# A change to a kernel

A Trainium2 kernel in Tile. Each change is traced through the code before it is run; then its result is given, and at the end why.

## The inputs

From the reference program:

~~~python
D_MODEL = 2048
BATCH = 1
SEQ = 256
DEPTH = 1
N_BRANCH = 4
BRANCH_WIDTH = 512
EPS = 1e-6
N_MOD = 6
DA_HEADS = 4
DA_QK_DIM = 64
DA_V_DIM = 128
Q_BLOCK = 128
N_BUCKETS = 32
MAX_DISTANCE = 128
ML_HEADS = 4
ML_DIM = 128
ML_CONV = 4
GLA_HEADS = 4
GLA_DK = 64
GLA_DV = 128
GLA_RANK = 16
GLA_TAU = 16.0
CHUNK = 64
S5_CH = 16
S5_GROUPS = BRANCH_WIDTH // S5_CH
S5_STATE = 64
FFN_HIDDEN = -(-(8 * D_MODEL) // (3 * 256)) * 256
DA_QK_W = DA_HEADS * 2 * DA_QK_DIM
DA_V_W = DA_HEADS * DA_V_DIM
ML_W = ML_HEADS * ML_DIM
GLA_K_W = GLA_HEADS * GLA_DK
GLA_V_W = GLA_HEADS * GLA_DV
IN_SPLITS = (DA_QK_W, DA_QK_W, DA_V_W,
             ML_W, ML_W, ML_W, ML_W, ML_HEADS, ML_HEADS,
             GLA_K_W, GLA_K_W, GLA_V_W, GLA_V_W, GLA_RANK,
             BRANCH_WIDTH)
IN_WIDTH = sum(IN_SPLITS)
kernel_name = 'hybrid_gated_parallel_mixer_trunk'
~~~

The reference program's inputs, by name, type and shape:

~~~text
x: float32 [1, 256, 2048]
c: float32 [1, 2048]
ada_w: float32 [1, 2048, 12288]
ada_b: float32 [1, 12288]
norm_g: float32 [1, 4, 2048]
w_in: float32 [1, 2048, 5656]
rel_bias: float32 [32, 4]
diff_lambda: float32 [1, 4, 64]
ml_conv: float32 [1, 4, 1024]
ml_gate_b: float32 [1, 2, 4]
gla_wa2: float32 [1, 16, 256]
gla_ba: float32 [1, 256]
s5_a_re: float32 [1, 32, 64]
s5_a_im: float32 [1, 32, 64]
s5_log_dt: float32 [1, 32]
s5_b_re: float32 [1, 32, 64, 16]
s5_b_im: float32 [1, 32, 64, 16]
s5_c_re: float32 [1, 32, 16, 64]
s5_c_im: float32 [1, 32, 16, 64]
s5_d: float32 [1, 32, 16]
s5_glu_w: float32 [1, 512, 512]
s5_glu_b: float32 [1, 512]
w_branch: float32 [1, 4, 512, 2048]
w_gate: float32 [1, 4, 2048, 2048]
b_gate: float32 [1, 4, 2048]
w_out: float32 [1, 2048, 2048]
ffn_w_in: float32 [1, 2048, 11264]
ffn_w_out: float32 [1, 5632, 2048]
~~~

## The kernel

This version passes the check below.

~~~python
import math
from contextlib import ExitStack
import numpy as np
import concourse.bass as bass
import concourse.tile as tile
from concourse import mybir
from concourse._compat import with_exitstack
F32 = mybir.dt.float32
F32R = mybir.dt.float32r
I32 = mybir.dt.int32
AF = mybir.ActivationFunctionType
ALU = mybir.AluOpType
AX = mybir.AxisListType
PSUM = bass.MemoryType.PSUM
DRAM = bass.MemoryType.DRAM
P = 128
SEQ = 256
D = 2048
NK = D // P
HID = 5632
NJ = HID // P
EPS = 1e-6
LAM_INIT = 0.8 - 0.6 * math.exp(-0.3 * 0)
ROUNDS = (4, 4, 4, 4)
CH = 1024
NB = 4
NR = 3
NF4 = 15
NA = 4
NPRE = 1
AR = (0.5, 0.5, 0.5, 0.5)
AB = 1
NATIVE = ()
S5R = (0.67, 0.67, 0.67, 0.67)
NLEAD = 4
GROUPS = ("gl_r", "gl_v", "da_q", "da_k", "da_v", "s5_u", "ml_q", "ml_k", "ml_v", "ml_o", "gl_qk")
TOKEN_MAJOR = ("da_v", "ml_v", "ml_o", "gl_v", "gl_r")
NEG = -1.0e30
MAGIC = 12582912.0
TWO_PI = 2.0 * math.pi
PI_LO = 3.1415925
VP = {}
_o = 0
for _n, _w in (("ada_b", 96), ("norm_g", 64), ("b_gate", 64), ("glu_b", 4), ("s5_d", 4), ("gla_ba", 2),
               ("conv", 32), ("a_re", 16), ("a_im", 16), ("log_dt", 16), ("ml_gb", 2)):
    VP[_n] = (_o, _o + _w)
    _o += _w
VPW = _o
@with_exitstack
def trunk(ctx: ExitStack, tc: tile.TileContext, A: dict, out: bass.AP, dbg=None):
    nc = tc.nc
    ve, se, te, sy = nc.vector, nc.scalar, nc.tensor, nc.sync
    def tt(o, a, b, op):
        return ve.tensor_tensor(out=o, in0=a, in1=b, op=op)
    def ts(o, a, s1, s2, op0, op1=None):
        if op1 is None:
            return ve.tensor_scalar(out=o, in0=a, scalar1=s1, scalar2=None, op0=op0)
        return ve.tensor_scalar(out=o, in0=a, scalar1=s1, scalar2=s2, op0=op0, op1=op1)
    def stt(o, a, s, b, op0, op1, accum=None):
        return ve.scalar_tensor_tensor(out=o, in0=a, scalar=s, in1=b, op0=op0, op1=op1, accum_out=accum)
    def act(o, i, f, bias=None, scale=None, accum=None):
        kw = {}
        if bias is not None:
            kw["bias"] = bias
        if scale is not None:
            kw["scale"] = scale
        if accum is not None:
            kw["accum_out"] = accum
        return se.activation(out=o, in_=i, func=f, **kw)
    def mm(o, l, r, start, stop):
        return te.matmul(o, lhsT=l, rhs=r, start=start, stop=stop, skip_group_check=True)
    def tap(name, ap):
        if dbg is not None and name in dbg:
            sy.dma_start(dbg[name], ap)
    MUL, ADD, SUB, MAX, MIN = ALU.mult, ALU.add, ALU.subtract, ALU.max, ALU.min
    cp = ctx.enter_context(tc.tile_pool(name="cp", bufs=1))
    ring = ctx.enter_context(tc.tile_pool(name="ring", bufs=1))
    hxp = ctx.enter_context(tc.tile_pool(name="hxp", bufs=NK))
    pmm = ctx.enter_context(tc.tile_pool(name="pmm", bufs=4, space=PSUM))
    pmx = ctx.enter_context(tc.tile_pool(name="pmx", bufs=2, space=PSUM))
    ps5 = ctx.enter_context(tc.tile_pool(name="ps5", bufs=1, space=PSUM))
    def mmtile():
        return pmm.tile([P, 512], F32, name="mmt", tag="mmt")
    def mxtile():
        return pmx.tile([P, 512], F32, name="mxt", tag="mxt")
    early = [None]
    def load(src, ada=False):
        if ada and early[0] is not None:
            raw = early[0].tile([P, 2048], F32, name="raw0", tag="raw0", bufs=NA)
        else:
            raw = ring.tile([P, 2048], F32, name="raw", tag="raw", bufs=NR)
        w = src.shape[-1]
        sy.dma_start(raw[:, :w], src)
        return raw[:, :w]
    def split(raw, pool=None, nb=NB):
        pool = pool or ring
        parts = []
        for h in range(0, raw.shape[-1], CH):
            s = raw[:, h : min(h + CH, raw.shape[-1])]
            n = s.shape[-1]
            hi = pool.tile([P, CH], F32R, name="whi", tag="whi", bufs=nb)
            lo = pool.tile([P, CH], F32R, name="wlo", tag="wlo", bufs=nb)
            se.copy(hi[:, :n], s)
            tt(lo[:, :n], s, hi[:, :n].bitcast(F32), SUB)
            parts.append((hi, lo))
        def get(off, width):
            hi, lo = parts[off // CH]
            o = off % CH
            return hi[:, o : o + width], lo[:, o : o + width]
        return get
    def weights(src, pool=None, nb=NB):
        return split(load(src), pool, nb)
    cb = cp.tile([P, D], F32, name="cb")
    vp = cp.tile([P, VPW], F32, name="vp")
    ones = cp.tile([P, P], F32, name="ones")
    ve.memset(ones, 1.0)
    epst = cp.tile([P, 1], F32, name="epst")
    ve.memset(epst, EPS)
    def V(name):
        a, b = VP[name]
        return vp[:, a:b]
    mixers = ExitStack()
    f4 = mixers.enter_context(tc.tile_pool(name="f4", bufs=NF4))
    first = ExitStack()
    fp = first.enter_context(tc.tile_pool(name="fp", bufs=1))
    early[0] = fp
    def f4t(name):
        return f4.tile([P, 4, 256], F32, name=name, tag="f4")
    for q in range(2):
        t = f4t("crow").rearrange("p a b -> p (a b)")
        sy.dma_start(t[0:1, :], A["c_row"][:, q * 1024 : q * 1024 + 1024])
        for b in range(2):
            ps = mmtile()
            mm(ps, ones[0:1, :], t[0:1, b * 512 : b * 512 + 512], True, True)
            c = q * 1024 + b * 512
            act(cb[:, c : c + 512], ps, AF.Silu)
    ada = cp.tile([P, 96], F32, name="ada")
    def ada_tile(v, j):
        raw = load(A["ada"][v, j], ada=True)
        col = ada[:, v * 16 + j : v * 16 + j + 1]
        stt(raw, raw, 1.0, cb, MUL, MUL, accum=col)
        if v > 1 and j == 15:
            tt(ada[:, v * 16 : v * 16 + 16], ada[:, v * 16 : v * 16 + 16], vp[:, v * 16 : v * 16 + 16], ADD)
    for j in range(NPRE):
        ada_tile(0, j)
        ada_tile(1, j)
    sy.dma_start(vp, A["vp"])
    xq = []
    for q in range(4):
        t = f4t(f"xT{q}")
        sy.dma_start(t, A["xT"][:, 4 * q : 4 * q + 4, :])
        xq.append(t)
    pss = mxtile()
    for q in range(4):
        sq = f4t("sq")
        act(sq, xq[q], AF.Square)
        for k in range(4):
            mm(pss[:, :256], ones, sq[:, k, :], q == 0 and k == 0, q == 3 and k == 3)
    rb = fp.tile([P, 256], F32, name="rb")
    act(rb, pss[:, :256], AF.Sqrt, bias=epst, scale=1.0 / D)
    ve.reciprocal(out=rb, in_=rb)
    amul = cp.tile([P, 32], F32, name="amul")
    hx = []
    def chunks():
        for j in range(NK):
            for v in range(2):
                if j >= NPRE:
                    ada_tile(v, j)
                    yield
            x = xq[j // 4][:, j % 4, :]
            tt(ada[:, j : 32 : 16], ada[:, j : 32 : 16], vp[:, j : 32 : 16], ADD)
            t = hxp.tile([P, 512], F32R, name="hx", tag="hx")
            a = amul[:, j : j + 1]
            stt(a, ada[:, 16 + j : 17 + j], 1.0, vp[:, 96 + j : 97 + j], ADD, MUL)
            stt(x, x, a, rb, MUL, MUL)
            act(x, x, AF.Identity, bias=ada[:, j : j + 1])
            se.copy(t[:, 0:256], x)
            tt(t[:, 256:512], x, t[:, 0:256].bitcast(F32), SUB)
            hx.append(t)
            yield
    chunk_steps = chunks()
    def mm3(o, whl, xhl, start, stop):
        wh, wl = whl
        mm(o, wh, xhl[:, 0:256], start, False)
        mm(o, wh, xhl[:, 256:512], False, False)
        mm(o, wl, xhl[:, 0:256], False, stop)
    def mm3t(o, whl, xhl, tok, start, stop):
        wh, wl = whl
        xh = xhl[:, tok * P : tok * P + P]
        xl = xhl[:, 256 + tok * P : 256 + tok * P + P]
        mm(o, xh, wh, start, False)
        mm(o, xh, wl, False, False)
        mm(o, xl, wh, False, stop)
    proj = {}
    held = {"gl_r": [mxtile(), mxtile()],
            "gl_v": [ps5.tile([P, 512], F32, name="hs0", tag="ys"), ps5.tile([P, 512], F32, name="hs1", tag="bu")]}
    small = cp.tile([P, 256], F32, name="small")
    def group_mm(gname, banks, get, ks, f, l):
        for b in range(2):
            if gname in TOKEN_MAJOR:
                for i, (o, k) in enumerate(ks):
                    mm3t(banks[b], get(o * 512, 512), hx[k], b, f and i == 0, l and i == len(ks) - 1)
            else:
                for n in range(2):
                    for i, (o, k) in enumerate(ks):
                        mm3(banks[b][:, n * 256 : n * 256 + 256], get(o * 512 + (2 * b + n) * P, P),
                            hx[k], f and n == 0 and i == 0, l and i == len(ks) - 1)
    def group_out(gname, banks, first):
        if first:
            proj[gname] = f4t(gname)
        flat = proj[gname].rearrange("p a b -> p (a b)")
        for b in range(2):
            dst = flat[:, b * 512 : b * 512 + 512]
            if first:
                se.copy(dst, banks[b])
            else:
                tt(dst, banks[b], dst, ADD)
    def need(j):
        while len(hx) <= j:
            next(chunk_steps)
    k0 = 0
    for r, kr in enumerate(ROUNDS):
        last = r == len(ROUNDS) - 1
        ahead = 0 if last else 3 * ROUNDS[r + 1]
        rest = GROUPS
        if r == 0:
            lead, rest = GROUPS[:NLEAD], GROUPS[NLEAD:]
            lb = {g: held[g] if g in held else [mmtile(), mmtile()] for g in lead}
            for ka in range(0, kr, 2):
                kb = min(ka + 2, kr)
                need(kb - 1)
                for g, gname in enumerate(lead):
                    get = weights(A["w_in0"][g][:, ka * 512 : kb * 512])
                    group_mm(gname, lb[gname], get, [(k - ka, k) for k in range(ka, kb)], ka == 0, kb == kr)
            for gname in lead:
                if gname not in held:
                    group_out(gname, lb[gname], True)
        need(k0 + kr - 1)
        for i, gname in enumerate(rest):
            g = GROUPS.index(gname)
            gets = [weights(A[f"w_in{r}"][g][:, c : min(c + 2048, kr * 512)]) for c in range(0, kr * 512, 2048)]
            def get(off, width):
                return gets[off // 2048](off % 2048, width)
            keep = gname in held
            banks = held[gname] if keep else [mmtile(), mmtile()]
            group_mm(gname, banks, get, [(k, k0 + k) for k in range(kr)], r == 0 or not keep, True)
            if not keep or last:
                group_out(gname, banks, r == 0 or keep)
            for _ in range(ahead * (i + 1) // len(rest) - ahead * i // len(rest)):
                next(chunk_steps)
        get = weights(A[f"w_sm{r}"])
        bank = mmtile()
        for k in range(kr):
            mm3(bank[:, :256], get(k * P, P), hx[k0 + k], k == 0, k == kr - 1)
        if r == 0:
            se.copy(small, bank[:, :256])
        else:
            tt(small, bank[:, :256], small, ADD)
        k0 += kr
    for n in GROUPS:
        tap(n, proj[n])
    tap("small", small)
    tap("ada", ada)
    first.close()
    early[0] = None
    mt = mixers.enter_context(tc.tile_pool(name="mt", bufs=2, reuse_waits="tile"))
    def A1(shape, name):
        return mt.tile(shape, F32, name=name, tag="A1", bufs=6)
    def A2(shape, name):
        return mt.tile(shape, F32, name=name, tag="A2", bufs=5)
    ident = cp.tile([P, P], F32, name="ident")
    sy.dma_start(ident, A["ident"])
    tri = mt.tile([P, P], F32, name="tri", tag="tri", bufs=1)
    sy.dma_start(tri, A["tri"])
    biasT = f4t("biasT")
    nlam = mt.tile([P, 1], F32, name="nlam", tag="nlam", bufs=1)
    dpool = mixers.enter_context(tc.tile_pool(name="dpool", bufs=1, space=DRAM))
    otag = {}
    def otile(i, h):
        t = mt.tile([P, 256], F32, name=f"o{i}{h}", tag="o", bufs=8)
        otag[i, h] = t
        return t
    def put_o(i, src):
        for h in range(4):
            ps = mxtile()
            for tb in range(2):
                te.transpose(ps[:, tb * P : tb * P + P], src[:, tb, h * P : h * P + P], ident)
            se.copy(otile(i, h), ps[:, 0:256])
            yield
    def rms_scale(ss, n, c):
        act(ss, ss, AF.Sqrt, bias=epst[: ss.shape[0]], scale=1.0 / n)
        ve.reciprocal(out=ss, in_=ss)
        if c != 1.0:
            ts(ss, ss, c, None, MUL)
    def mixer_da():
        oh = A2([33, 384], "oh")
        sy.dma_start(oh, A["onehot"])
        rl = mt.tile([33, 4], F32, name="rl", tag="rl", bufs=1)
        sy.dma_start(rl, A["relb"])
        flip = A1([P, P], "flip")
        sy.dma_start(flip, A["flip"])
        dl = A1([P, 256], "dl")
        sy.dma_start(dl, A["dlam"].broadcast_to([P, 256]))
        ps = mxtile()
        mm(ps[:4, :384], rl, oh, True, True)
        srow = A2([4, 384], "srow")
        se.copy(srow, ps[:4, :384])
        sd = dpool.tile([4, 384], F32, name="sd")
        sy.dma_start(sd, srow)
        hank = f4t("hank")
        src = bass.AP(tensor=sd.tensor, offset=sd.offset, ap=[[1, P], [384, 4], [1, 256]])
        sy.dma_start(hank, src)
        yield
        for hp in range(2):
            ps = mxtile()
            for n in range(2):
                mm(ps[:, n * 256 : n * 256 + 256], flip, hank[:, 2 * hp + n, :], n == 0, True)
            se.copy(biasT[:, 2 * hp : 2 * hp + 2, :].rearrange("p a b -> p (a b)"), ps)
        dv = dl.rearrange("p (a b d) -> p a b d", a=2, b=2)
        pr = A1([P, 2, 64], "pr")
        tt(pr, dv[:, :, 0, :], dv[:, :, 1, :], MUL)
        d2 = mt.tile([P, 2], F32, name="d2", tag="d2", bufs=1)
        ve.tensor_reduce(out=d2, in_=pr, axis=AX.X, op=ADD)
        act(d2, d2, AF.Exp)
        tt(nlam, d2[:, 1:2], d2[:, 0:1], SUB)
        ts(nlam, nlam, LAM_INIT, None, SUB)
        tap("biasT", biasT)
        yield
        q, k, v = proj["da_q"], proj["da_k"], proj["da_v"].rearrange("p a b -> p (a b)").rearrange(
            "p (t f) -> p t f", t=2)
        ob = f4t("oda").rearrange("p a b -> p (a b)").rearrange("p (t f) -> p t f", t=2)
        ss = mt.tile([P, 8], F32, name="ssa", tag="ssa", bufs=1)
        for h in range(4):
            L = [A2([P, 384], "lg") for _ in range(2)]
            st = mt.tile([P, 12], F32, name="st", tag="st")
            for m in range(2):
                ps = mxtile()
                pr = slice(m * 64, m * 64 + 64)
                mm(ps[:, 0:P], q[pr, h, 0:P], k[pr, h, 0:P], True, True)
                mm(ps[:, P:384], q[pr, h, P:256], k[pr, h, :], False, True)
                stt(L[m][:, 0:P], ps[:, 0:P], 0.125, biasT[:, h, P:256], MUL, ADD)
                stt(L[m][:, P:384], ps[:, P:384], 0.125, biasT[:, h, :], MUL, ADD)
            yield
            for tb, js in ((0, slice(0, P)), (1, slice(P, 384))):
                for m in range(2):
                    c = 2 * tb + m
                    ve.tensor_reduce(out=st[:, c : c + 1], in_=L[m][:, js], axis=AX.X, op=MAX, negate=True)
                    act(L[m][:, js], L[m][:, js], AF.Exp, bias=st[:, c : c + 1], accum=st[:, 4 + c : 5 + c])
            ve.reciprocal(out=st[:, 8:12], in_=st[:, 4:8])
            ts(st[:, 9:12:2], st[:, 9:12:2], nlam, None, MUL)
            yield
            for tb in range(2):
                J = P * (tb + 1)
                js = slice(0, P) if tb == 0 else slice(P, 384)
                c = 8 + 2 * tb
                ts(L[0][:, js], L[0][:, js], st[:, c : c + 1], None, MUL)
                stt(L[0][:, js], L[1][:, js], st[:, c + 1 : c + 2], L[0][:, js], MUL, ADD)
                pt = mxtile()
                for jb in range(tb + 1):
                    te.transpose(pt[:, jb * P : jb * P + P], L[0][:, (tb + jb) * P : (tb + jb) * P + P], ident)
                pT = A1([P, 256], "pT")
                se.copy(pT[:, :J], pt[:, :J])
                yield
                po = mxtile()
                for jb in range(tb + 1):
                    mm(po[:, :P], pT[:, jb * P : jb * P + P], v[:, jb, h * P : h * P + P], jb == 0, jb == tb)
                o = ob[:, tb, h * P : h * P + P]
                se.copy(o, po[:, :P])
                junk = A1([P, P], "jk")
                act(junk, o, AF.Square, accum=ss[:, tb * 4 + h : tb * 4 + h + 1])
            yield
        rms_scale(ss, P, 1.0 - LAM_INIT)
        o8 = ob.rearrange("p t (h e) -> p (t h) e", h=4)
        tt(o8, o8, ss.unsqueeze(2).broadcast_to([P, 8, P]), MUL)
        tap("o_a", ob)
        yield
        yield from put_o(0, ob)
    def log_sigmoid(z, e):
        act(e, z, AF.Abs)
        act(e, e, AF.Exp, scale=-1.0)
        act(e, e, AF.Ln, bias=1.0)
        stt(z, z, 0.0, e, MIN, SUB)
    def mixer_ml():
        sel = A2([4, 4, P], "sel")
        sy.dma_start(sel, A["sel"])
        qc, kc = f4t("mlqc"), f4t("mlkc")
        for src, dst, t0 in ((proj["ml_q"], qc, 0), (proj["ml_k"], kc, 4)):
            for j in range(4):
                w = V("conv")[:, (t0 + j) * 4 : (t0 + j) * 4 + 4]
                act(dst[:, j, :], src[:, j, :], AF.Copy, scale=w[:, 3:4])
                for s in (1, 2, 3):
                    stt(dst[:, j, s:], src[:, j, : 256 - s], w[:, 3 - s : 4 - s], dst[:, j, s:], MUL, ADD)
                yield
            act(dst, dst, AF.Silu)
            yield
        so = proj["ml_o"]
        act(so, so, AF.Sigmoid)
        ps = mxtile()
        mm(ps[:4, 0:256], ident[:, 0:4], small, True, True)
        mm(ps[:4, 256:512], ident[:, 4:8], small, False, True)
        gb = V("ml_gb")
        u = A1([4, 256], "mlu")
        lf = A1([4, 256], "mlf")
        act(u, ps[:4, 0:256], AF.Identity, bias=gb[:4, 0:1])
        act(lf, ps[:4, 256:512], AF.Identity, bias=gb[:4, 1:2])
        log_sigmoid(lf, A1([4, 256], "mle"))
        yield
        cm = A1([4, 256], "mcm")
        Bc = A1([4, 256], "mB")
        zr4 = A1([4, 256], "mz")
        ve.memset(zr4, 0.0)
        ve.tensor_tensor_scan(out=Bc, data0=zr4, data1=lf, initial=0.0, op0=ADD, op1=ADD)
        tt(u, u, Bc, SUB)
        ve.tensor_tensor_scan(out=cm, data0=zr4, data1=u, initial=0.0, op0=ADD, op1=MAX)
        tt(Bc, Bc, cm, ADD)
        act(Bc, Bc, AF.Exp, scale=-1.0)
        yield
        psc = mxtile()
        for b in range(2):
            mm(psc[:, b * 4 : b * 4 + 4], u[:, b * P : b * P + P], ident[:4, 0:4], b == 0, True)
        for b in range(2):
            mm(psc[:, 8 + b * 4 : 12 + b * 4], Bc[:, b * P : b * P + P], ident[:4, 0:4], False, True)
        col = mt.tile([P, 16], F32, name="mcol", tag="mcol", bufs=1)
        se.copy(col, psc[:, 0:16])
        yield
        v = proj["ml_v"].rearrange("p a b -> p (a b)").rearrange("p (t f) -> p t f", t=2)
        sov = so.rearrange("p a b -> p (a b)").rearrange("p (t f) -> p t f", t=2)
        ob = f4t("oml").rearrange("p a b -> p (a b)").rearrange("p (t f) -> p t f", t=2)
        trib = tri.unsqueeze(1).broadcast_to([P, 4, P])
        for hp in range(2):
            pb = mxtile()
            for n in range(2):
                mm(pb[:, n * 256 : n * 256 + 256], sel[:, 2 * hp + n, :], cm, n == 0, True)
            M = A2([P, 4, P], "mM")
            tt(M, pb.rearrange("p (a b) -> p a b", b=P), trib, ADD)
            E = []
            for n in range(2):
                h = 2 * hp + n
                e = A2([P, 384], "mE")
                act(e[:, 0:128], M[:, 2 * n, :], AF.Exp, bias=col[:, h : h + 1])
                act(e[:, 128:256], pb[:, n * 256 + 128 : n * 256 + 256], AF.Exp, bias=col[:, h : h + 1])
                act(e[:, 256:384], M[:, 2 * n + 1, :], AF.Exp, bias=col[:, 4 + h : 5 + h])
                E.append(e)
            yield
            for n in range(2):
                h = 2 * hp + n
                e = E[n]
                ps = mxtile()
                mm(ps[:, 0:256], kc[:, h, 0:P], qc[:, h, :], True, True)
                mm(ps[:, 256:384], kc[:, h, P:256], qc[:, h, P:256], False, True)
                stt(e, ps[:, 0:384], float(P) ** -0.5, e, MUL, MUL)
                yield
                nm = mxtile().rearrange("p (t f) -> p t f", t=2)
                hs = slice(h * P, h * P + P)
                mm(nm[:, 0, 0:P], e[:, 0:128], v[:, 0, hs], True, True)
                mm(nm[:, 0, P : P + 1], e[:, 0:128], ones[:, 0:1], False, True)
                mm(nm[:, 1, 0:P], e[:, 128:256], v[:, 0, hs], False, False)
                mm(nm[:, 1, 0:P], e[:, 256:384], v[:, 1, hs], False, True)
                mm(nm[:, 1, P : P + 1], e[:, 128:256], ones[:, 0:1], False, False)
                mm(nm[:, 1, P : P + 1], e[:, 256:384], ones[:, 0:1], False, True)
                dn = mt.tile([P, 2], F32, name="mdn", tag="mdn")
                act(dn, nm[:, :, P], AF.Abs)
                tt(dn, dn, col[:, 8 + h : 16 : 4], MAX)
                ve.reciprocal(out=dn, in_=dn)
                for tb in range(2):
                    stt(ob[:, tb, hs], nm[:, tb, 0:P], dn[:, tb : tb + 1], sov[:, tb, hs], MUL, MUL)
                yield
        tap("o_b", ob)
        yield from put_o(1, ob)
    def mixer_gl():
        act(proj["gl_r"], proj["gl_r"], AF.Silu)
        wa = A1([P, 256], "wa")
        sy.dma_start(wa, A["wa2"])
        masks = f4t("gmask").rearrange("p a b -> p (a b)").rearrange("p (l j) -> p l j", l=8)
        sy.dma_start(masks, A["gmask"])
        ps = mxtile()
        for n in range(2):
            mm(ps[:, n * 256 : n * 256 + 256], wa[:, n * P : n * P + P], small, n == 0, True)
        z = A2([P, 512], "gz")
        for n in range(2):
            act(z[:, n * 256 : n * 256 + 256], ps[:, n * 256 : n * 256 + 256], AF.Identity,
                bias=V("gla_ba")[:, n : n + 1])
        log_sigmoid(z, A2([P, 512], "gle"))
        yield
        bc = A2([P, 512], "gbc")
        zero = A1([P, 256], "gzero")
        ve.memset(zero, 0.0)
        for n in range(2):
            ve.tensor_tensor_scan(out=bc[:, n * 256 : n * 256 + 256], data0=zero,
                                  data1=z[:, n * 256 : n * 256 + 256], initial=0.0, op0=ADD, op1=ADD)
        qk = proj["gl_qk"].rearrange("p a b -> p (a b)")
        v = proj["gl_v"].rearrange("p a b -> p (a b)").rearrange("p (t f) -> p t f", t=2)
        att = f4t("gatt").rearrange("p a b -> p (a b)").rearrange("p (r h j) -> p r h j", r=2, h=4)
        ve.memset(att, 0.0)
        atx = A2([P, 2, 2, P], "gatx")
        yield
        def products(qs, ks, lvl):
            for par in range(2):
                ps = mxtile().rearrange("p (h j) -> p h j", h=4)
                pr = slice(par * 64, par * 64 + 64)
                if lvl == "x":
                    for hh in range(2):
                        o = hh * 256
                        mm(ps[:, hh, :], ks[pr, o : o + P], qs[pr, o + P : o + 256], hh == 0, True)
                    se.copy(atx[:, par], ps[:, 0:2, :])
                else:
                    for c in range(4):
                        o = c * P
                        mm(ps[:, c, :], ks[pr, o : o + P], qs[pr, o : o + P], c == 0, True)
                    ve.copy_predicated(
                        out=att[:, par],
                        mask=masks[:, lvl : lvl + 1, :].bitcast(I32).broadcast_to([P, 4, P]), data=ps)
        products(qk[:, 0:512], qk[:, 512:1024], 7)
        yield
        for li, L in enumerate((128, 64, 32, 16, 8, 4, 2, 1)):
            nb = 512 // (2 * L)
            E = A2([P, 512], "gE")
            bv = bc.rearrange("p (n l) -> p n l", l=2 * L)
            tt(E.rearrange("p (n l) -> p n l", l=2 * L), bv,
               bv[:, :, L - 1 : L].broadcast_to([P, nb, 2 * L]), SUB)
            act(E, E, AF.Abs)
            act(E, E, AF.Exp, scale=-1.0 / 16.0)
            qe = A2([P, 512], "gqe")
            ke = A2([P, 512], "gke")
            tt(qe, qk[:, 0:512], E, MUL)
            tt(ke, qk[:, 512:1024], E, MUL)
            yield
            products(qe, ke, "x" if L == 128 else li - 1)
            yield
        ob = f4t("ogl").rearrange("p a b -> p (a b)").rearrange("p (t f) -> p t f", t=2)
        rr = proj["gl_r"].rearrange("p a b -> p (a b)").rearrange("p (t f) -> p t f", t=2)
        for tb in range(2):
            ps = mxtile()
            for h in range(4):
                hs = slice(h * P, h * P + P)
                mm(ps[:, hs], att[:, h % 2, (h // 2) * 2 + tb, :], v[:, tb, hs], h == 0, tb == 0)
                if tb == 1:
                    mm(ps[:, hs], atx[:, h % 2, h // 2, :], v[:, 0, hs], False, True)
            ss = mt.tile([P, 4], F32, name="gss", tag="gss")
            for h in range(4):
                junk = A1([P, P], "jk")
                act(junk, ps[:, h * P : h * P + P], AF.Square, scale=0.125, accum=ss[:, h : h + 1])
            rms_scale(ss, P, 0.125)
            for h in range(4):
                hs = slice(h * P, h * P + P)
                stt(ob[:, tb, hs], ps[:, hs], ss[:, h : h + 1], rr[:, tb, hs], MUL, MUL)
            yield
        tap("o_c", ob)
        yield from put_o(2, ob)
    def mixer_s5():
        sp = mt.tile([P, 20, 16], F32, name="sp", tag="sp", bufs=1)
        are, aim, ldt = V("a_re"), V("a_im"), V("log_dt")
        (dt, mag, th, k_, r_, si, co, t0, t1, den, nr, ni, fr, fi, ph, pl, t2, t3) = (sp[:, i, :] for i in range(18))
        act(dt, ldt, AF.Exp)
        tt(mag, dt, are, MUL)
        act(mag, mag, AF.Exp)
        tt(th, dt, aim, MUL)
        ts(k_, th, 1.0 / TWO_PI, MAGIC, MUL, ADD)
        ts(k_, k_, MAGIC, None, SUB)
        c1 = 6.28125
        c2 = float(np.array(int(np.float32(TWO_PI - c1).view(np.int32)) & ~0xFFF, np.int32).view(np.float32))
        c3 = TWO_PI - c1 - c2
        stt(r_, k_, -c1, th, MUL, ADD)
        stt(r_, k_, -c2, r_, MUL, ADD)
        stt(r_, k_, -c3, r_, MUL, ADD)
        ts(r_, r_, PI_LO, -PI_LO, MIN, MAX)
        act(si, r_, AF.Sin)
        act(t0, r_, AF.Abs)
        hp = mt.tile([P, 1], F32, name="hp", tag="hp", bufs=1)
        ve.memset(hp, math.pi / 2)
        act(co, t0, AF.Sin, bias=hp, scale=-1.0)
        yield
        ts(ph, r_, 1.0 / TWO_PI, 192.0, MUL, ADD)
        ts(ph, ph, 192.0, None, SUB)
        stt(pl, ph, -c1, r_, MUL, ADD)
        stt(pl, ph, -c2, pl, MUL, ADD)
        stt(pl, ph, -c3, pl, MUL, ADD)
        ts(pl, pl, 1.0 / TWO_PI, None, MUL)
        stt(nr, co, 1.0, mag, MUL, MUL)
        ts(nr, nr, -1.0, None, ADD)
        tt(ni, si, mag, MUL)
        tt(den, are, are, MUL)
        tt(t0, aim, aim, MUL)
        tt(den, den, t0, ADD)
        ve.reciprocal(out=den, in_=den)
        tt(fr, nr, are, MUL)
        tt(t0, ni, aim, MUL)
        tt(fr, fr, t0, ADD)
        tt(fr, fr, den, MUL)
        tt(fi, ni, are, MUL)
        tt(t0, nr, aim, MUL)
        tt(fi, fi, t0, SUB)
        tt(fi, fi, den, MUL)
        yield
        iota = mt.tile([P, 256], F32, name="iota", tag="iota", bufs=1)
        sy.dma_start(iota, A["iota"])
        u = proj["s5_u"]
        z = u
        def sbt(shape, name):
            return mt.tile(shape, F32, name=name, tag="sb", bufs=5)
        for n in range(4):
            bd = sbt([P, 2, 4, 32], "bd")
            sy.dma_start(bd, A["s5_b"][:, :, 4 * n : 4 * n + 4, :])
            cd = sbt([P, 2, 4, 32], "cd")
            sy.dma_start(cd, A["s5_c"][:, :, 4 * n : 4 * n + 4, :])
            ts(cd[:, 1], cd[:, 1], -1.0, None, MUL)
            frb = fr[:, 4 * n : 4 * n + 4].unsqueeze(2).broadcast_to([P, 4, 32])
            fib = fi[:, 4 * n : 4 * n + 4].unsqueeze(2).broadcast_to([P, 4, 32])
            ba = sbt([P, 2, 4, 32], "ba")
            bb = sbt([P, 2, 4, 32], "bb")
            for c in range(2):
                tt(ba[:, c], bd[:, c], frb, MUL)
                tt(bb[:, c], bd[:, 1 - c], fib, MUL)
            tt(ba[:, 0], ba[:, 0], bb[:, 0], SUB)
            tt(ba[:, 1], ba[:, 1], bb[:, 1], ADD)
            bbT = sbt([P, 2, P], "bbT")
            pb = ps5.tile([P, 2, 256], F32, name="bu", tag="bu")
            for c in range(2):
                te.transpose(pb[:, c, 0:P], ba[:, c].rearrange("p t f -> p (t f)"), ident)
            se.copy(bbT, pb[:, :, 0:P])
            yield
            ys = ps5.tile([P, 256], F32, name="ys", tag="ys")
            for ii in range(4):
                i = 4 * n + ii
                rows = slice(ii * 32, ii * 32 + 32)
                cs = mt.tile([P, 2, 256], F32, name="cs", tag="cs")
                fx = mt.tile([P, 256], F32, name="fx", tag="fx", bufs=1)
                ts(fx, iota, ph[:, i : i + 1], MAGIC, MUL, ADD)
                ts(fx, fx, MAGIC, None, SUB)
                stt(fx, iota, ph[:, i : i + 1], fx, MUL, SUB)
                stt(fx, iota, pl[:, i : i + 1], fx, MUL, ADD)
                ts(fx, fx, 0.5, -0.5, MIN, MAX)
                act(cs[:, 1], fx, AF.Sin, scale=2 * PI_LO)
                act(fx, fx, AF.Abs)
                act(cs[:, 0], fx, AF.Sin, bias=hp, scale=-2 * PI_LO)
                if i == 0:
                    tap("cs0", cs)
                bu = ps5.tile([P, 2, 256], F32, name="bu", tag="bu")
                for c in range(2):
                    mm(bu[:, c, :], bbT[rows, c, :], u[rows, n, :], c == 0, True)
                Cb = cs[:, 0:1, :].broadcast_to([P, 2, 256])
                Sb = cs[:, 1:2, :].broadcast_to([P, 2, 256])
                pc = mt.tile([P, 2, 256], F32, name="pc", tag="s5w", bufs=4)
                pq = mt.tile([P, 2, 256], F32, name="pq", tag="s5w", bufs=4)
                tt(pc, bu, Cb, MUL)
                tt(pq, bu, Sb, MUL)
                tt(pc[:, 0], pc[:, 0], pq[:, 1], ADD)
                tt(pc[:, 1], pc[:, 1], pq[:, 0], SUB)
                zz = mt.tile([P, 2, 256], F32, name="zz", tag="s5w", bufs=4)
                mg = mag[:, i : i + 1].broadcast_to([P, 256])
                for c in range(2):
                    ve.tensor_tensor_scan(out=zz[:, c, :], data0=mg, data1=pc[:, c, :], initial=0.0,
                                          op0=MUL, op1=ADD)
                yield
                xc = mt.tile([P, 2, 256], F32, name="xc", tag="s5w", bufs=4)
                xs = mt.tile([P, 2, 256], F32, name="xs", tag="s5w", bufs=4)
                tt(xc, zz, Cb, MUL)
                tt(xs, zz, Sb, MUL)
                tt(xc[:, 0], xc[:, 0], xs[:, 1], SUB)
                tt(xc[:, 1], xc[:, 1], xs[:, 0], ADD)
                for c in range(2):
                    mm(ys[rows, :], cd[:, c, ii, :], xc[:, c, :], c == 0, c == 1)
                yield
            stt(z[:, n, :], u[:, n, :], V("s5_d")[:, n : n + 1], ys, MUL, ADD)
            tap(f"y{n}", z[:, n, :])
            act(z[:, n, :], z[:, n, :], AF.Gelu_apprx_tanh)
            yield
        gw = load(A["glu_w"])
        for n in range(4):
            pg = mxtile()
            for k in range(4):
                mm(pg[:, :256], gw[:, k * 512 + n * P : k * 512 + n * P + P], z[:, k, :], k == 0, k == 3)
            sg = mt.tile([P, 256], F32, name="sg", tag="fx", bufs=1)
            act(sg, pg[:, :256], AF.Sigmoid, bias=V("glu_b")[:, n : n + 1])
            tt(otile(3, n), sg, z[:, n, :], MUL)
            yield
    done = [0]
    adacc = [0]
    todo = [(v, j) for v in (2, 3, 4) for j in range(NK)]
    def take_ada(n):
        for _ in range(n):
            if todo:
                ada_tile(*todo.pop(0))
    sig = {}
    def gate_unit(i, n):
        if n % 4 == 0:
            sig[i, n // 4] = f4t(f"sig{i}{n // 4}")
        get = weights(A["w_gate"][i, n])
        if n % 2 == 0:
            gate_unit.bank = mmtile()
        bank = gate_unit.bank[:, (n % 2) * 256 : (n % 2) * 256 + 256]
        for k in range(NK):
            mm3(bank, get(k * P, P), hx[k], k == 0 and n % 2 == 0, k == NK - 1)
        act(sig[i, n // 4][:, n % 4, :], bank, AF.Identity, bias=V("b_gate")[:, i * 16 + n : i * 16 + n + 1])
        if n == NK - 1:
            for q in range(4):
                act(sig[i, q], sig[i, q], AF.Sigmoid)
    merged = []
    osplit = {}
    def branch_unit(i, ng):
        native = i in NATIVE
        if native:
            raw = load(A["w_branch"][i, ng])
        else:
            if ng == 0:
                for k in range(4):
                    tag, n = ("s5w", 4) if i == 3 else ("A2", 5)
                    t = mt.tile([P, 512], F32R, name="os", tag=tag, bufs=n)
                    se.copy(t[:, 0:256], otag[i, k])
                    tt(t[:, 256:512], otag[i, k], t[:, 0:256].bitcast(F32), SUB)
                    osplit[i, k] = t
            get = weights(A["w_branch"][i, ng])
        take_ada(AB)
        for b in range(2):
            bank = mmtile()
            for n in range(2):
                for k in range(4):
                    c = k * 512 + (2 * b + n) * P
                    o = bank[:, n * 256 : n * 256 + 256]
                    f = n == 0 and k == 0
                    if native:
                        mm(o, raw[:, c : c + P], otag[i, k], f, k == 3)
                    else:
                        mm3(o, get(c, P), osplit[i, k], f, k == 3)
            s = sig[i, ng].rearrange("p a b -> p (a b)")[:, b * 512 : b * 512 + 512]
            tt(s, bank, s, MUL)
            if i > 0:
                m = sig[0, ng].rearrange("p a b -> p (a b)")[:, b * 512 : b * 512 + 512]
                tt(m, m, s, ADD)
            if i == 3:
                for n in range(2):
                    t = hxp.tile([P, 512], F32R, name="mx", tag="hx")
                    merged.append(t)
                    mv = m[:, n * 256 : n * 256 + 256]
                    se.copy(t[:, 0:256], mv)
                    tt(t[:, 256:512], mv, t[:, 0:256].bitcast(F32), SUB)
    def chain(*gs):
        for g in gs:
            yield from g
    serial, s5 = chain(mixer_da(), mixer_ml(), mixer_gl()), mixer_s5()
    def drive(g, steps):
        for _ in range(steps):
            if next(g, "end") == "end":
                return
    def until(g, i):
        while (i, 3) not in otag:
            next(g)
    def gates(i):
        for n in range(NK):
            gate_unit(i, n)
            drive(serial, 3)
            done[0] += S5R[i]
            while done[0] >= 1:
                done[0] -= 1
                drive(s5, 1)
            adacc[0] += AR[i]
            while adacc[0] >= 1:
                adacc[0] -= 1
                take_ada(1)
    gates(0)
    gates(1)
    until(serial, 1)
    for i in range(2):
        for ng in range(4):
            branch_unit(i, ng)
    gates(2)
    until(serial, 2)
    for ng in range(4):
        branch_unit(2, ng)
    gates(3)
    until(s5, 3)
    for ng in range(4):
        branch_unit(3, ng)
    for i in range(4):
        tap(f"mg{i}", sig[0, i])
    mixers.close()
    late = ctx.enter_context(tc.tile_pool(name="late", bufs=1, reuse_waits="tile"))
    x1 = []
    for tok in range(2):
        t = late.tile([P, D], F32, name=f"x1_{tok}")
        sy.dma_start(t, A["x_tok"][tok])
        x1.append(t)
    rowd = ctx.enter_context(tc.tile_pool(name="rowd", bufs=2, space=DRAM))
    def gate_row(v, gidx):
        g = cp.tile([P, 16], F32, name=f"gcol{v}")
        tt(g, ada[:, v * 16 : v * 16 + 16], V("norm_g")[:, gidx * 16 : gidx * 16 + 16], MUL)
        ps = mxtile()
        te.transpose(ps[:16, :P], g, ident)
        gt = cp.tile([16, P], F32, name=f"grow{v}", tag="grow")
        se.copy(gt, ps[:16, :P])
        row = rowd.tile([16, P], F32, name=f"rowd{v}", tag="rowd")
        sy.dma_start(row, gt)
        return row.rearrange("a b -> (a b)").unsqueeze(0)
    hid_stack = ExitStack()
    mid = hid_stack.enter_context(tc.tile_pool(name="mid", bufs=1, reuse_waits="tile"))
    gm = mid.tile([P, D], F32, name="gm")
    sy.dma_start(gm, gate_row(2, 1).broadcast_to([P, D]))
    mixt = [mid.tile([P, D], F32, name=f"mixt{tok}") for tok in range(2)]
    def sqsum(src, dst):
        j = mid.tile([P, 512], F32, name="sqj", tag="sqj", bufs=1)
        act(j, src, AF.Square, accum=dst)
    def token_major(src, xhl, nkq, cg, out_fn, ahead=1, pool=None, nb=NB):
        banks = [mmtile(), mmtile()]
        kq = 0
        while kq < nkq:
            n = ahead if kq == nkq - ahead else 1
            gets = [weights(src[cg, kq + i], pool, nb) for i in range(n)]
            for tok in range(2):
                for i in range(n):
                    for k in range(4):
                        mm3t(banks[tok], gets[i](k * 512, 512), xhl[4 * (kq + i) + k], tok,
                             kq + i == 0 and k == 0, kq + i == nkq - 1 and k == 3)
                if kq + n == nkq:
                    out_fn(tok, banks[tok])
            kq += n
    st1 = [mid.tile([P, 12], F32, name=f"st1_{tok}") for tok in range(2)]
    h2 = []
    def second_norm(tok):
        st = st1[tok]
        ve.tensor_reduce(out=st[:, 4:5], in_=st[:, 0:4], axis=AX.X, op=ADD)
        rms_scale(st[:, 4:5], D, 1.0)
        for q in range(4):
            cs_ = slice(q * 512, q * 512 + 512)
            stt(x1[tok][:, cs_], mixt[tok][:, cs_], st[:, 4:5], x1[tok][:, cs_], MUL, ADD)
            act(mixt[tok][:, cs_], x1[tok][:, cs_], AF.Square, accum=st[:, 5 + q : 6 + q])
        ve.tensor_reduce(out=st[:, 9:10], in_=st[:, 5:9], axis=AX.X, op=ADD)
        rms_scale(st[:, 9:10], D, 1.0)
        tap(f"x1_{tok}", x1[tok])
        for q in range(4):
            cs_ = slice(q * 512, q * 512 + 512)
            ts(mixt[tok][:, cs_], x1[tok][:, cs_], st[:, 9:10], None, MUL)
            ps = mxtile()
            for i in range(4):
                te.transpose(ps[:, i * P : i * P + P], mixt[tok][:, (4 * q + i) * P : (4 * q + i) * P + P], ident)
            for i in range(4):
                j = 4 * q + i
                if tok == 0:
                    h2.append(hxp.tile([P, 512], F32R, name=f"h2_{j}", tag="hx"))
                hf = mid.tile([P, P], F32, name="hf2", tag="hf2", bufs=2)
                ts(hf, ps[:, i * P : i * P + P], amul[:, 16 + j : 17 + j], ada[:, 48 + j : 49 + j], MUL, ADD)
                hi = h2[j][:, tok * P : tok * P + P]
                se.copy(hi, hf)
                tt(h2[j][:, 256 + tok * P : 256 + tok * P + P], hf, hi.bitcast(F32), SUB)
    def mix_out(cg):
        cs_ = slice(cg * 512, cg * 512 + 512)
        def f(tok, bank):
            sqsum(bank, st1[tok][:, cg : cg + 1])
            tt(mixt[tok][:, cs_], bank, gm[:, cs_], MUL)
            if cg == 3:
                second_norm(tok)
        return f
    for cg in range(4):
        take_ada(len(todo))
        if cg < 3:
            token_major(A["w_out"], merged, 4, cg, mix_out(cg))
        else:
            token_major(A["w_out"], merged, 4, cg, mix_out(cg), 4, mid, 8)
        if cg == 0:
            act(st1[0][:, 11:12], st1[0][:, 0:1], AF.Sqrt)
            stt(amul[:, 16:32], ada[:, 64:80], 1.0, vp[:, 96 + 32 : 96 + 48], ADD, MUL)
    hid_stack.close()
    hp_ = ctx.enter_context(tc.tile_pool(name="hp", bufs=1, reuse_waits="tile"))
    hid = []
    for j in range(NJ):
        bank = mmtile()
        gets = [weights(A["ffn_in"][j, s]) for s in range(2)]
        order = [(k, s) for s in range(2) for k in range(NK)] if j else [(k, s) for k in range(NK) for s in range(2)]
        for k, s in order:
            mm3(bank[:, s * 256 : s * 256 + 256], gets[s](k * P, P), h2[k], s == 0 and k == 0, k == NK - 1)
        sa = hp_.tile([P, 256], F32, name="sa", tag="sa", bufs=2)
        act(sa, bank[:, 0:256], AF.Silu)
        tt(sa, bank[:, 256:512], sa, MUL)
        t = hp_.tile([P, 512], F32R, name=f"hid{j}")
        se.copy(t[:, 0:256], sa)
        tt(t[:, 256:512], sa, t[:, 0:256].bitcast(F32), SUB)
        hid.append(t)
        if j % 2 == 0 and j // 2 < NK:
            ada_tile(5, j // 2)
    grow = gate_row(5, 3)
    gf = []
    for q in range(4):
        t = hxp.tile([P, 512], F32, name="gf", tag="hx")
        sy.dma_start(t, grow[:, q * 512 : q * 512 + 512].broadcast_to([P, 512]))
        gf.append(t)
    st2 = [cp.tile([P, 6], F32, name=f"st2_{tok}") for tok in range(2)]
    yt = {}
    def ffn_out(cg):
        def f(tok, bank):
            jt = hxp.tile([P, 512], F32, name="jt", tag="hx")
            act(jt, bank, AF.Square, accum=st2[tok][:, cg : cg + 1])
            y = hxp.tile([P, 512], F32, name="yt", tag="hx")
            tt(y, bank, gf[cg], MUL)
            yt[tok, cg] = y
        return f
    for cg in range(4):
        token_major(A["ffn_out"], hid, NJ // 4, cg, ffn_out(cg), 2 if cg == 3 else 1)
        if cg == 0:
            act(st2[0][:, 5:6], st2[0][:, 0:1], AF.Sqrt)
    for tok in range(2):
        rs = st2[tok][:, 4:5]
        ve.tensor_reduce(out=rs, in_=st2[tok][:, 0:4], axis=AX.X, op=ADD)
        rms_scale(rs, D, 1.0)
        for cg in range(4):
            xs = x1[tok][:, cg * 512 : cg * 512 + 512]
            stt(xs, yt[tok, cg], rs, xs, MUL, ADD)
            (sy if cg % 2 == 0 else se).dma_start(out[tok, :, cg * 512 : cg * 512 + 512], xs)
def layout(i):
    f = np.float32
    c_ = np.ascontiguousarray
    a = {}
    x = np.asarray(i["x"], f)[0]
    a["x_tok"] = c_(x.reshape(2, P, D))
    a["xT"] = c_(x.T.reshape(NK, P, SEQ).transpose(1, 0, 2))
    a["c_row"] = c_(np.asarray(i["c"], f).reshape(1, D))
    a["ada"] = c_(np.asarray(i["ada_w"], f)[0].T.reshape(6, NK, P, D))
    def fm(v, n):
        return np.asarray(v, f).reshape(n, P).T
    def st(v):
        return np.asarray(v, f).reshape(16, P).T
    vp = np.zeros((P, VPW), f)
    def put(name, arr):
        s, e = VP[name]
        vp[: arr.shape[0], s:e] = arr
    put("ada_b", fm(i["ada_b"], 96))
    put("norm_g", fm(i["norm_g"], 64))
    put("b_gate", fm(i["b_gate"], 64))
    put("glu_b", fm(i["s5_glu_b"], 4))
    put("s5_d", fm(i["s5_d"], 4))
    put("gla_ba", fm(i["gla_ba"], 2))
    put("conv", np.asarray(i["ml_conv"], f)[0].reshape(4, 8, P).transpose(2, 1, 0).reshape(P, 32))
    put("a_re", st(i["s5_a_re"]))
    put("a_im", st(i["s5_a_im"]))
    put("log_dt", st(np.repeat(np.asarray(i["s5_log_dt"], f).reshape(32, 1), 64, axis=1)))
    put("ml_gb", np.asarray(i["ml_gate_b"], f)[0].T)
    a["vp"] = vp
    w = np.asarray(i["w_in"], f)[0]
    start = {"da_q": 0, "da_k": 512, "da_v": 1024, "ml_q": 1536, "ml_k": 2048, "ml_v": 2560, "ml_o": 3072,
             "gl_qk": 3592, "gl_v": 4104, "gl_r": 4616, "s5_u": 5144}
    sm = np.zeros((D, P), f)
    sm[:, 0:8] = w[:, 3584:3592]
    sm[:, 8:24] = w[:, 5128:5144]
    k0 = 0
    for r, kr in enumerate(ROUNDS):
        rows = slice(k0 * P, (k0 + kr) * P)
        a[f"w_in{r}"] = np.stack([w[rows, start[g] : start[g] + 512].reshape(kr, P, 512).transpose(1, 0, 2)
                                  .reshape(P, kr * 512) for g in GROUPS])
        a[f"w_sm{r}"] = c_(sm[rows].reshape(kr, P, P).transpose(1, 0, 2).reshape(P, kr * P))
        k0 += kr
    a["w_gate"] = c_(np.asarray(i["w_gate"], f)[0].reshape(4, NK, P, NK, P).transpose(0, 3, 2, 1, 4)
                     .reshape(4, NK, P, D))
    a["w_branch"] = c_(np.asarray(i["w_branch"], f)[0].reshape(4, 4, P, 4, 512).transpose(0, 3, 2, 1, 4)
                       .reshape(4, 4, P, D))
    a["w_out"] = c_(np.asarray(i["w_out"], f)[0].reshape(4, 4, P, 4, 512).transpose(3, 0, 2, 1, 4)
                    .reshape(4, 4, P, D))
    a["ffn_in"] = c_(np.asarray(i["ffn_w_in"], f)[0].reshape(NK, P, 2, NJ, P).transpose(3, 2, 1, 0, 4)
                     .reshape(NJ, 2, P, D))
    a["ffn_out"] = c_(np.asarray(i["ffn_w_out"], f)[0].reshape(11, 4, P, 4, 512).transpose(3, 0, 2, 1, 4)
                      .reshape(4, 11, P, D))
    a["glu_w"] = c_(np.asarray(i["s5_glu_w"], f)[0].reshape(4, P, 512).transpose(1, 0, 2).reshape(P, D))
    wa = np.zeros((P, 256), f)
    wa[8:24] = np.asarray(i["gla_wa2"], f)[0]
    a["wa2"] = wa
    a["dlam"] = c_(np.asarray(i["diff_lambda"], f).reshape(1, 256))
    a["relb"] = np.concatenate([np.asarray(i["rel_bias"], f), np.full((1, 4), NEG, f)])
    def bd(v, chan_first):
        v = np.asarray(v, f)[0]
        v = v.transpose(0, 2, 1) if chan_first else v
        o = np.zeros((P, 16, 32), f)
        for t in range(16):
            for g in range(2):
                o[g * 64 : g * 64 + 64, t, g * 16 : g * 16 + 16] = v[2 * t + g]
        return o
    a["s5_b"] = np.stack([bd(i["s5_b_re"], False), bd(i["s5_b_im"], False)], axis=1)
    a["s5_c"] = np.stack([bd(i["s5_c_re"], True), bd(i["s5_c_im"], True)], axis=1)
    a["ident"] = np.eye(P, dtype=f)
    a["flip"] = c_(np.eye(P, dtype=f)[::-1])
    jj, tt_ = np.meshgrid(np.arange(P), np.arange(P), indexing="ij")
    a["tri"] = np.where(jj <= tt_, 0.0, NEG).astype(f)
    gm = np.zeros((P, 8, P), f)
    for li, L in enumerate((64, 32, 16, 8, 4, 2, 1)):
        gm[:, li, :] = ((jj < tt_) & (jj // (2 * L) == tt_ // (2 * L)) & (jj // L != tt_ // L)).astype(f)
    gm[:, 7, :] = np.eye(P, dtype=f)
    a["gmask"] = gm
    sel = np.zeros((4, 4, P), f)
    for h in range(4):
        sel[h, h, :] = -1.0
    a["sel"] = sel
    n = 255 - np.arange(384)
    nf = np.maximum(n, 1).astype(f)
    big = 16 + (np.log(nf / f(16)) / f(math.log(8.0)) * f(16)).astype(np.int32)
    bucket = np.where(n < 16, n, np.minimum(big, 31))
    oh = np.zeros((33, 384), f)
    for m in range(384):
        oh[32 if n[m] < 0 else bucket[m], m] = 1.0
    a["onehot"] = oh
    a["iota"] = np.broadcast_to(np.arange(256, dtype=f), (P, 256)).copy()
    return a
def kernel(**inputs):
    import concourse.bacc as _bacc
    from concourse.bass_utils import run_bass_kernel_spmd as _run
    nc = _bacc.Bacc("TRN2", target_bir_lowering=False, num_devices=1)
    host = layout(inputs)
    arrays, aps = {}, {}
    for name, arr in host.items():
        arrays[f"in_{name}"] = arr
        aps[name] = nc.dram_tensor(f"in_{name}", arr.shape, F32, kind="ExternalInput").ap()
    out = nc.dram_tensor("out_x", (2, P, D), F32, kind="ExternalOutput").ap()
    with tile.TileContext(nc) as tc:
        trunk(tc, aps, out)
    r = _run(nc, [arrays], core_ids=[0])
    return r.results[0]["out_x"].reshape(1, SEQ, D)
~~~

## The check

Each version is built for the chip and then run in the instruction-level simulator with its race detector on. The run must end, and the outputs must be finite and agree with the reference within bounds. A version can fail by a data race, a semaphore race, a deadlock, NaN or inf, wrong values, a read of memory that it has not written, or a refusal by the build. The simulator fills memory that was never written with NaN and refuses most reads of bytes that still belong to an earlier tile. Tile gives a tile its slot at its first write; tiles of one tag take their slots in the order in which the code first writes them, while other ready work may be reordered; a deadlock over slots is found when the kernel is built. The race detector takes semaphore waits and drains, with what follows from them, as order. Queue order serves between TensorE's matmuls and transposes, except in the row-tile case below; on another engine it does not order a compute instruction's write after an earlier compute instruction's read, whatever the distance. It also counts as data races, when nothing orders them, two engines on one PSUM bank and 32-partition quadrant, reads included; two matmuls from different row tiles of one tiling mode into one bank and quadrant; and two Pool instructions in which different Q7 cores both read or both write the same 16 partitions, the cores being counted from each operand's start partition. A wait on an engine's compute instruction covers its earlier compute instructions. Most reads of SBUF or PSUM bytes last written under another tensor's name are refused, padding included.

## Change 1, to the kernel above

~~~diff
--- before.py
+++ after.py
@@ -27,11 +27,13 @@
 NR = 3
 NF4 = 15
 NA = 4
+HP = 300
+SER = 3
 NPRE = 1
-AR = (0.5, 0.5, 0.5, 0.5)
+AR = (.25,.25,.5,.5)
 AB = 1
 NATIVE = ()
-S5R = (0.67, 0.67, 0.67, 0.67)
+S5R = (.75,.75,.6,.6)
 NLEAD = 4
 GROUPS = ("gl_r", "gl_v", "da_q", "da_k", "da_v", "s5_u", "ml_q", "ml_k", "ml_v", "ml_o", "gl_qk")
 TOKEN_MAJOR = ("da_v", "ml_v", "ml_o", "gl_v", "gl_r")
@@ -748,7 +750,7 @@
     def gates(i):
         for n in range(NK):
             gate_unit(i, n)
-            drive(serial, 3)
+            drive(serial, SER)
             done[0] += S5R[i]
             while done[0] >= 1:
                 done[0] -= 1
@@ -804,6 +806,7 @@
         kq = 0
         while kq < nkq:
             n = ahead if kq == nkq - ahead else 1
+            take_ada(1)
             gets = [weights(src[cg, kq + i], pool, nb) for i in range(n)]
             for tok in range(2):
                 for i in range(n):
@@ -815,7 +818,7 @@
             kq += n
     st1 = [mid.tile([P, 12], F32, name=f"st1_{tok}") for tok in range(2)]
     h2 = []
-    def second_norm(tok):
+    def residual(tok):
         st = st1[tok]
         ve.tensor_reduce(out=st[:, 4:5], in_=st[:, 0:4], axis=AX.X, op=ADD)
         rms_scale(st[:, 4:5], D, 1.0)
@@ -826,6 +829,8 @@
         ve.tensor_reduce(out=st[:, 9:10], in_=st[:, 5:9], axis=AX.X, op=ADD)
         rms_scale(st[:, 9:10], D, 1.0)
         tap(f"x1_{tok}", x1[tok])
+    def second_norm(tok):
+        st = st1[tok]
         for q in range(4):
             cs_ = slice(q * 512, q * 512 + 512)
             ts(mixt[tok][:, cs_], x1[tok][:, cs_], st[:, 9:10], None, MUL)
@@ -844,13 +849,18 @@
     def mix_out(cg):
         cs_ = slice(cg * 512, cg * 512 + 512)
         def f(tok, bank):
-            sqsum(bank, st1[tok][:, cg : cg + 1])
-            tt(mixt[tok][:, cs_], bank, gm[:, cs_], MUL)
-            if cg == 3:
-                second_norm(tok)
+            if cg < 3:
+                sqsum(bank, st1[tok][:, cg : cg + 1])
+                tt(mixt[tok][:, cs_], bank, gm[:, cs_], MUL)
+                return
+            with tc.high_priority(offset=HP * tok):
+                sqsum(bank, st1[tok][:, cg : cg + 1])
+                tt(mixt[tok][:, cs_], bank, gm[:, cs_], MUL)
+                residual(tok)
+            second_norm(tok)
         return f
     for cg in range(4):
-        take_ada(len(todo))
+        take_ada(len(todo) - (12, 8, 4, 0)[cg])
         if cg < 3:
             token_major(A["w_out"], merged, 4, cg, mix_out(cg))
         else:
~~~

### Trace

1. The hunks, in order.
   - Constants: new `HP = 300` and `SER = 3`. `AR` goes from all 0.5 to (.25,.25,.5,.5), and `S5R` from 0.67 to (.75,.75,.6,.6).
   - `gates`: `drive(serial, 3)` becomes `drive(serial, SER)`.
   - `token_major`: `take_ada(1)` is added to each trip, touching the `raw` tag (3 slots) and columns of `ada`.
   - `second_norm` is split into `residual` (st1, x1, mixt) and `second_norm` (mxt banks, hf2, hx).
   - `mix_out`: at cg 3, sqsum, the gm product and `residual` run under `tc.high_priority(offset=HP * tok)`.
   - The cg loop: `take_ada(len(todo))` becomes `take_ada(len(todo) - (12, 8, 4, 0)[cg])`.

2. `SER` is 3, so the serial generator is driven as before. That hunk alters nothing.

3. `S5R`: how far does s5 get inside `gates`? The yields of `mixer_s5` are 2 before the n loop, then 1 + 8 + 1 = 10 for each of four n, so 42 before `gw = load(A["glu_w"])`. Driven steps are 16*.75*2 = 24, then 32*.6 = 19.2, giving 19, so 43. Step 43 falls at the last unit of `gates(3)`: it loads gw and does n = 0.
   One more ada load may follow there, then `until(s5, 3)` runs the remaining three. gw holds one of three `raw` slots and ada takes another, whose only readers are the `stt` itself. The gw readers need z, mxt banks and the `fx` tag, none of which waits on that ada tile. The `s5w` tag is reused by `os` only in `branch_unit(3, 0)`, after `until`. No slot cycle appears.

4. `AR`: how many entries of `todo` are popped before w_out? `todo` holds 48: (2,0..15), (3,0..15), (4,0..15). Branch units take `AB` = 1 each.
   - `gates(0)`: 16*.25 = 4, total 4.
   - `gates(1)`: 4, total 8.
   - Eight branch units: total 16.
   - `gates(2)`: 8, total 24.
   - Four branch units: total 28.
   - `gates(3)`: 8, total 36.
   - Four branch units: total 40.
   The old rates gave 32 + 16 = 48, an empty list. Now 8 remain: (4,8) to (4,15). Fractions .25 and .5 are exact, so no rounding changes this.

5. Is gate 2 complete when `gate_row(2, 1)` reads `ada[:, 32:48]`? Entries 1 to 16 are all v = 2, and the bias add of `if v > 1 and j == 15:` follows (2,15). All popped by the end of the first eight branch units. This closes. v = 3 (columns 48 to 63) is entries 17 to 32 and is also complete.

6. v = 4 is the scale for the second norm, columns 64 to 79. The cg loop by hand:
   - cg 0: `take_ada(8 - 12)` is `range(-4)`, no pops.
   - `token_major` at cg 0 has nkq = 4 and ahead = 1. Trips kq = 0, 1, 2, 3 each call `take_ada(1)`, popping (4,8), (4,9), (4,10), (4,11). Left: 4.
   - After that call, still at cg 0, the unchanged lines run: `if cg == 0:` and `stt(amul[:, 16:32], ada[:, 64:80], 1.0, vp[:, 96 + 32 : 96 + 48], ADD, MUL)`.
   - cg 1: `take_ada(4 - 8)`, none; the four trips pop (4,12) to (4,15), and the bias add for v = 4 is issued only then.

7. Who writes `ada[:, 76:80]` before that read? `col = ada[:, v * 16 + j : v * 16 + j + 1]` with v = 4, j = 12..15 is columns 76 to 79, written as the `accum` of the `stt` in `ada_tile`. Those calls come at cg 1, after the read in program order.
   Other writes to `ada`: `ada[:, j : 32 : 16]` touches columns 0 to 31, the v = 2 and v = 3 adds touch 32 to 63, the v = 4 add touches 64 to 79 but is issued only at cg 1, and `ada_tile(5, ...)` touches 80 to 95 later. There is no memset. `ada` is a single tile of `cp` (bufs 1), opened before the other pools, so nothing else put finite data there under that name.
   Might Tile move the later writes before the read? The dependence is read before write on overlapping bytes as traced, so the later accumulators wait for the `stt`. The read therefore meets four columns never written, on every schedule.

8. Even columns 64 to 75 are wrong: the bias of `vp[:, 64:80]` has not been added, since the add sits behind j == 15. Finite wrong values would follow there, but the unwritten columns are met in the same instruction. `amul[:, 28:32]` would be NaN from the fill and would enter `ts(hf, ps[...], amul[:, 16 + j : 17 + j], ada[:, 48 + j : 49 + j], MUL, ADD)` for j = 12..15, then h2 and the FFN.

9. Remaining places: at cg 3 `token_major` has ahead = 4, so kq = 0 equals nkq - ahead, one trip; `take_ada(1)` finds `todo` empty. In `take_ada`, `load` uses the ring because `early[0]` is None, and vp, cb and ada are all live in `cp`.

10. `high_priority`: tok 0 gets offset 0 and tok 1 gets 300. Could tok 1's residual starve tok 0? Both use `sqj` (1 slot), first written in code order, tok 0 first; `residual` takes no mxt bank, no hf2 and no hx slot. It touches st1[1], x1[1] and mixt[1], separate tiles from tok 0's. The order of reads and writes within a token stays traced: x1 is written by `residual` before `second_norm` reads it. No cycle or unordered access appears. How the context manager treats offset 0 is not printed.

11. Operands of the new code are the old ones moved; the engines and memories are unchanged. Space does not grow.

12. Weighing: the certain fault is the read of `ada[:, 76:80]` at cg 0, four trips too early for the deferred work, with the missing v = 4 bias beside it. The new tuple (12, 8, 4, 0) defers the ada work, while the `amul` line stayed at cg 0. The first thing met is a read of never-written SBUF, which the simulator holds as NaN. The forecast is a failure at that `stt`, named as a read of unwritten memory; the neighbouring possibility is that it is reported as the NaN it produces.

Verdict before the run: it reads memory that it has not written, or goes out of bounds (chance of passing: 2 in 100).

### Result

The version read memory that it had not written, or went out of bounds.

~~~text
RuntimeError: Attempt to read data for sbuf tensor ada_101 (id: 12) accessed memory that's partially uninitialized
~~~

## Why change 1 failed

Another version passed the same check. Against the failing version:

~~~diff
--- before.py
+++ after.py
@@ -30,10 +30,10 @@
 HP = 300
 SER = 3
 NPRE = 1
-AR = (.25,.25,.5,.5)
+AR = (0.5, 0.5, 0.5, 0.5)
 AB = 1
 NATIVE = ()
-S5R = (.75,.75,.6,.6)
+S5R = (0.67, 0.67, 0.67, 0.67)
 NLEAD = 4
 GROUPS = ("gl_r", "gl_v", "da_q", "da_k", "da_v", "s5_u", "ml_q", "ml_k", "ml_v", "ml_o", "gl_qk")
 TOKEN_MAJOR = ("da_v", "ml_v", "ml_o", "gl_v", "gl_r")
~~~

The rates in `AR = (.25,.25,.5,.5)` give 4 + 4 + 8 + 8 = 24 pops of `todo` in `gates`. The sixteen branch units add 16, so 40 of the 48 entries are gone and (4,8) to (4,15) remain. At cg 0, `take_ada(len(todo) - (12, 8, 4, 0)[cg])` is `take_ada(-4)`, which pops none. The four trips of `token_major` pop (4,8) to (4,11). Then, still at cg 0, `stt(amul[:, 16:32], ada[:, 64:80], ...)` reads columns 76 to 79, which are accumulated only at cg 1. The message names `ada_101` as partially uninitialized but no instruction; by the code this `stt` is the only read of `ada` that meets columns not yet written.

The rule comes from the message and the check: most reads of unwritten memory are refused, that of this `stt` among them. The repair's `AR = (0.5, 0.5, 0.5, 0.5)` gives 32 + 16 = 48, so `todo` is empty before w_out. That cures this order, though the thresholds then have nothing to do and the early `amul` line stays. In the starting kernel, `take_ada(len(todo))` also stood before the read. The `S5R` change has no part in it.

A chip would be harmed too (not run): by the code, `amul[:, 28:32]` would come from leftover bytes, and columns 64 to 75 would lack their bias.

The trace in hindsight. Steps 4, 6 and 7 decided it: 40 pops, eight left, four of them made at cg 0, and columns 76 to 79 read before their writers. The count stands on recounting. Step 10 rests partly on the unprinted treatment of `high_priority`; the passing version keeps those lines, so in the simulator that doubt is settled. The missing v = 4 bias of step 8 was a second fault; the passing version does not have it, since (4,15) is popped by the last branch unit.

To carry over. When a change slows or defers work drawn from a queue, count the entries left at each point and check every unmoved reader of the results, here the `amul` line at cg 0, against the last pop it needs.
